# A change to a kernel

A Trainium2 kernel in raw Bass. Each change is traced through the code before it is run; then its result is given, and at the end why.

## The inputs

From the reference program:

~~~python
D_MODEL = 1024
BATCH = 1
SEQ = 256
DEPTH = 2
N_MEM = 256
EPS = 1e-6
A_WIDTH = D_MODEL // 2
A_CONV = 3
B_HEADS = 8
B_HEAD_DIM = D_MODEL // (2 * B_HEADS)
DILATED_PATTERN = ((128, 1), (512, 4), (2048, 16))
C_HEADS = 8
C_HEAD_DIM = D_MODEL // C_HEADS
C_CONV = 4
C_CHUNK = 64
X_HEADS = 4
X_HEAD_DIM = 64
D_FF = 2816
N_EXPERTS = 8
TOP_K = 2
D_FF_EXPERT = D_FF // 2
N_EVEN = (DEPTH + 1) // 2
N_ODD = DEPTH // 2
N_META = 16
BLOCK = 128
D_INNER = 2 * D_MODEL
SSD_HEAD_DIM = 64
SSD_HEADS = D_INNER // SSD_HEAD_DIM
SSD_GROUPS = 8
SSD_HEADS_PER_GROUP = SSD_HEADS // SSD_GROUPS
SSD_STATE = 128
CONV_WIDTH = 4
CONV_DIM = D_INNER + 2 * SSD_GROUPS * SSD_STATE
ATTN_HEAD_DIM = 64
ATTN_Q_HEADS = D_MODEL // ATTN_HEAD_DIM
ATTN_KV_HEADS = ATTN_Q_HEADS // 4
ATTN_REP = ATTN_Q_HEADS // ATTN_KV_HEADS
D_ATTN = ATTN_Q_HEADS * ATTN_HEAD_DIM
D_KV = ATTN_KV_HEADS * ATTN_HEAD_DIM
WINDOW = 128
ROPE_THETA = 10000.0
N_BRANCH = 2
D_FF_2 = 4 * D_MODEL
def setup_inputs(seed=0):
    out = dict(first_inputs(seed))
    for name, value in second_inputs(seed + 1).items():
        if name != "x":
            out[name + "_2"] = value
    return out
def setup_inputs(seed=0):
    import zlib
    import numpy as np
    out = dict(_drawn_inputs(seed))
    spreads = {}
    factors = {'norm_xattn': 8.0,
     'ev_k_norm': 2.894,
     'xa_q_norm': 2.935,
     'norm1_g_2': 3.955,
     'b_gate_2': 8.0,
     'conv_b_2': 8.0,
     'd_skip_2': 64.0,
     'ssd_norm_g_2': 5.996,
     'q_norm_g_2': 8.0,
     'k_norm_g_2': 8.0,
     'sinks_2': 26.243,
     'norm2_g_2': 2.953}
    for name, (base, spread) in spreads.items():
        noise = np.random.default_rng([zlib.crc32(name.encode()), seed]).standard_normal(out[name].shape)
        drawn = base * np.exp(spread * noise) if base else spread * noise
        out[name] = jnp.asarray(drawn.astype(out[name].dtype))
    for name, factor in factors.items():
        out[name] = (out[name] * factor).astype(out[name].dtype)
    return out
~~~

## The kernel

This version passes the check below. Parts that the changes do not touch are left out, as marked.

~~~python
from contextlib import ExitStack
import numpy as np
import concourse.bass as bass
from concourse import mybir
F32 = mybir.dt.float32
F32R = mybir.dt.float32r
U32 = mybir.dt.uint32
ALU = mybir.AluOpType
ACT = mybir.ActivationFunctionType
AX_X = mybir.AxisListType.X
P = 128
D = 1024
KD = D // P
SEQ = 256
EPS = 1e-6
# ... lines 16 to 19 left out
A_CONV = 3
D_FF = 2816
N_EXPERTS = 8
D_FFE = D_FF // 2
# ... lines 24 to 28 left out
N_META = 16
L2 = SEQ + N_META
# ... lines 31 to 34 left out
FF2 = 4 * D
CONV2 = 4
# ... lines 37 to 39 left out
SLOT = 2048
# ... lines 41 to 57 left out
        self.name, self.iters, self.slots, self.units, self.unit0 = name, iters, slots, units, unit0
        self.parts, self.part_end, self.last_part, self.first_used = 0, [], [0] * len(slots), []
        seen = set()
        for unit in units:
# ... lines 62 to 71 left out
    plan, order = {}, []
# ... lines 73 to 109 left out
        plan[name] = segs
# ... lines 111 to 114 left out
    for seg in order:
        looped = seg.iters > 1
        assert not looped or len(seg.slots) % RING == 0
        seg.unit_base, seg.part_base, seg.slot_base = units_before, parts_before, slots_before
        n, nu, npart = len(seg.slots), len(seg.units), seg.parts
        seg.ring = [(position + j) % RING for j in range(n)]
# ... lines 121 to 126 left out
        seg.dram_base = slots_before - reread
# ... lines 128 to 130 left out
        seen = list(fills)
        seg.full0, seg.full_step, seg.ring_free0, seg.split_free0 = [], [], [], []
# ... lines 133 to 157 left out
    for seg, after in zip(order, order[1:] + [None]):
        seg.after = after
        seg.split_cols = list(seg.slots)
# ... lines 161 to 167 left out
        s.ring, s.buf, s.full_step, s.split_cols = seg.ring, seg.buf, seg.full_step, seg.split_cols
# ... lines 169 to 171 left out
        s.unit_base = seg.unit_base + done * len(seg.units)
        s.part_base = seg.part_base + done * seg.parts
        s.slot_base = seg.slot_base + done * len(seg.slots)
        s.dram_base = seg.dram_base + done * len(seg.slots)
    a.after, b.after = b, seg.after
# ... lines 177 to 192 left out
    at, out = 0, {}
# ... lines 194 to 199 left out
        self.sem, self.base = sem, 0
    def at(self, n):
        return self.base + n
    def close(self, n):
        self.base += n
class Steps:
    def __init__(self, sem):
        self.sem, self.count = sem, 0
    def mark(self, ins):
        self.count += 1
        ins.then_inc(self.sem, 1)
        return self.count
    def link(self, eng, ins):
        eng.wait_ge(self.sem, self.mark(ins))
# ... lines 214 to 217 left out
        self.plan, self.order, self.n_slots = plan_stream()
# ... lines 219 to 224 left out
        self.part_done = self.sem("part_done")
        self.rounded = self.sem("slot_rounded")
        self.split = self.sem("slot_split")
        self.unit_free = self.sem("unit_free")
# ... lines 229 to 237 left out
        self.dve_steps = Steps(self.sem("dve_step"))
# ... lines 239 to 244 left out
        first = nc.lookup_mloc(self.router).addr + 4 * KD * N_EXPERTS
# ... lines 246 to 255 left out
        self.rstd = sb("rstd", [P, L2])
# ... lines 257 to 264 left out
        self.wh = [self.w_high[:, b, SHIFT:SHIFT + SLOT] for b in range(SPLITS)]
        self.wl = [self.w_low[:, b, SHIFT:SHIFT + SLOT] for b in range(SPLITS)]
# ... lines 267 to 269 left out
        self.ps = ctx.enter_context(nc.psum_tensor("ps", [P, 8, 512], F32))
    def sem(self, name):
        return self.ctx.enter_context(self.nc.semaphore(name))
    def counted(self, name):
        if name not in self.counts:
            self.counts[name] = Counted(self.sem(name))
        return self.counts[name]
    def par(self, name, first=0, n=1):
        at = self.par_at[name][0] + first
        return self.params[:, at:at + n]
    def par_dyn(self, name, first):
        return self.params[:, bass.ds(self.par_at[name][0] + first, 1)]
    def con(self, name, first=0, n=None, rows=P):
        at, size = self.con_at[name]
        return self.consts[0:rows, at + first:at + first + (size if n is None else n)]
# ... lines 285 to 303 left out
    def halves(self, T):
        v = self.act[:, 0:2 * KD * T].rearrange("p (i k t) -> p i k t", i=2, t=T)
        return v[:, 0], v[:, 1]
    def stage_end(self):
        self.stages += 1
        goal = 3 * self.stages
        for start in (self.block.tensor, self.block.scalar, self.block.vector):
            @start
            def _(eng):
                eng.drain().then_inc(self.stage_done, 1)
                eng.wait_ge(self.stage_done, goal)
# ... lines 315 to 320 left out
def at_dyn(view, first, n):
    return view[:, first:first + n] if isinstance(first, int) else view[:, bass.ds(first, n)]
def round_slot(p, act, seg, j, i):
    s = seg.ring[j]
    cols = seg.split_cols[j]
    act.wait_ge(p.full[s], i * seg.full_step[j] + seg.full0[j])
    if seg.split_free0[j] > 0:
        act.wait_ge(p.part_done, i * seg.parts + seg.split_free0[j])
    act.activation(p.split_of(seg)[0][seg.buf[j]][:, 0:cols], p.ring[:, s, 0:cols], ACT.Copy).then_inc(p.rounded, 1)
def rest_slot(p, dve, seg, j, i):
    s = seg.ring[j]
    cols = seg.split_cols[j]
    dve.wait_ge(p.rounded, i * len(seg.slots) + (seg.slot_base + j + 1))
    high, low = (half[seg.buf[j]][:, 0:cols] for half in p.split_of(seg))
    dve.tensor_tensor(low, p.ring[:, s, 0:cols], high.bitcast(F32),
                      ALU.subtract).then_inc(p.split, 1)
def next_slot(seg, j, i):
    if j + 1 < len(seg.slots):
        return seg, j + 1, i
    if seg.iters > 1:
        return seg, 0, i + 1
    return None if seg.after is None else (seg.after, 0, 0)
def same_buffers(seg, j, after):
# ... lines 344 to 358 stand in the diff
                        continue
                    number = seg.unit_base + j + 1
# ... lines 361 to 363 left out
                    for s in used:
                        b = seg.buf[s]
                        number = i * len(seg.slots) + (seg.slot_base + s + 1)
                        if s in seg.first_used[j]:
                            pe.wait_ge(p.rounded, number)
# ... lines 369 to 381 left out
                        mm.then_inc(p.part_done, 1)
            for i in range(seg.iters):
                body(i)
        pre_split = beside is not None and seg is p.plan[name][0]
# ... lines 386 to 392 stand in the diff
            beside()
        for unit_fn, split_fn, start in ((act_unit, round_slot, p.block.scalar), (dve_unit, rest_slot, p.block.vector)):
# ... lines 395 to 417 left out
def take_add(p, dst, T, per):
    def unit(dve, i, u, j, bank):
        out = at_dyn(dst, per * u, per)[:, :, 0:T]
        dve.tensor_tensor(out, bank, out, ALU.add).then_inc(p.unit_free, 1)
    return unit
# ... lines 423 to 429 stand in the diff
        act.activation(at_dyn(p.u, u, 1)[:, :, 0:T], at_dyn(src, u, 1)[:, :, 0:T], ACT.Square).then_inc(squares.sem, 1)
    def total():
        @p.block.gpsimd
        def _(pool):
            pool.wait_ge(squares.sem, squares.at(1))
            for k in range(1, KD - 1):
                pool.wait_ge(squares.sem, squares.at(k + 1))
                ins = pool.tensor_tensor(p.u[:, 0, 0:T], p.u[:, 0, 0:T], p.u[:, k, 0:T], ALU.add)
# ... lines 438 to 451 stand in the diff
    n = len(pairs)
    x_high, x_low = p.halves(T)
    sums, means, roots, normed, high, low = (p.counted(s) for s in ("sums_ready", "means_ready", "roots_ready", "normed", "high_ready", "low_ready"))
    @p.block.tensor
    def _(pe):
        keep_clock(p, pe, 19)
    @p.block.scalar
    def _(act):
        act.wait_ge(means.sem, means.at(1))
        act.activation(p.rstd[:, 0:T], p.rstd[:, 0:T], ACT.Sqrt).then_inc(roots.sem, 1)
        for c, ks in enumerate(pairs):
            act.wait_ge(normed.sem, normed.at(c + 1))
            act.activation(x_high[:, ks], p.u[:, ks, 0:T], ACT.Copy).then_inc(high.sem, 1)
    @p.block.vector
    def _(dve):
        dve.wait_ge(sums.sem, sums.at(1))
        dve.tensor_scalar(p.rstd[:, 0:T], p.ps[:, 7, 0:T], 1.0 / D, EPS, ALU.mult, ALU.add).then_inc(means.sem, 1)
        dve.wait_ge(roots.sem, roots.at(1))
        p.dve_steps.link(dve, dve.reciprocal(p.rstd[:, 0:T], p.rstd[:, 0:T]))
        for k in range(KD):
            ins = dve.scalar_tensor_tensor(p.u[:, k, 0:T], src[:, k, 0:T], p.par(gain, gain0 + k), p.rstd[:, 0:T], ALU.mult, ALU.mult)
            if k % 2:
                ins.then_inc(normed.sem, 1)
        for c, ks in enumerate(pairs):
            dve.wait_ge(high.sem, high.at(c + 1))
            dve.tensor_tensor(x_low[:, ks], p.u[:, ks, 0:T], x_high[:, ks].bitcast(F32), ALU.subtract).then_inc(low.sem, 1)
# ... lines 478 to 489 stand in the diff
        for c, chunk in enumerate(unit):
            for slot, k, col, xk, which in chunk[2 * part:2 * part + 2]:
                pe.matmul(p.ps[:, bank + c, 0:T], p.wh[b][:, col:col + P], x[0][:, xk, 0:T], start=(k == 0), stop=False)
    pe.wait_ge(p.split, seg.slot_base + s + 1)
    for c, chunk in enumerate(unit):
        for slot, k, col, xk, which in chunk:
            pe.matmul(p.ps[:, bank + c, 0:T], p.wl[b][:, col:col + P], x[0][:, xk, 0:T], start=False, stop=False)
    middle(pe)
    for part in range(KD // 2):
        pe.wait_ge(low.sem, low.at(part + 1 - KD // 2))
        for c, chunk in enumerate(unit):
# ... lines 501 to 503 left out
def unit_parts(p, pe, seg, bank, x, T, ready, done):
    unit = seg.units[0]
# ... lines 506 to 509 left out
    for part in range(KD // 2):
        ready(pe, part)
        for c, chunk in enumerate(unit):
# ... lines 513 to 517 left out
    for c, chunk in enumerate(unit):
        for slot, k, col, xk, which in chunk:
# ... lines 520 to 525 left out
    def _(pe):
        for g, (i, o, n, c0, m) in enumerate(groups):
            if g >= 4:
                pe.wait_ge(moved.sem, moved.at(g - 3))
            for c in range(m):
                mm = pe.transpose(p.ps[0:n, 4 + g % 4, c * P:(c + 1) * P], src[:, c0 + c, o:o + n], p.con("ident"))
            mm.then_inc(turned.sem, 1)
    @p.block.scalar
    def _(act):
        for g, (i, o, n, c0, m) in enumerate(groups):
            act.wait_ge(turned.sem, turned.at(g + 1))
            act.activation(dst[0:n, i, c0 * P:(c0 + m) * P], p.ps[0:n, 4 + g % 4, 0:m * P], ACT.Copy).then_inc(moved.sem, 1)
# ... lines 538 to 541 left out
    T = SEQ
    x_high, x_low = p.halves(T)
    sq = p.u[:, :, 0:T]
    turned, moved, squares, sums, means, roots, normed, high = (p.counted(s) for s in (
        "turned", "moved", "squares_ready", "sums_ready", "means_ready", "roots_ready", "normed", "high_ready"))
# ... lines 547 to 612 left out
    q, k, v, v_mem, v_tok, gains, q_scale, fill, conv, cat, at = work
# ... lines 614 to 616 left out
    T = SEQ
    seg = p.plan["open"][0]
    N = len(seg.units)
    mem_sq, at = p.area(at, KD, T)
    mem_n, at = p.area(at, 2, 2, T)
    sq = p.work[:, 0:8 * T].rearrange("p (b k t) -> p b k t", b=4, k=2)
    rstd = p.rstd[:, 0:T]
    squares, sums, means, roots, normed, high, low = (p.counted(s) for s in (
        "squares_ready", "sums_ready", "means_ready", "roots_ready", "normed", "high_ready", "low_ready"))
# ... lines 626 to 736 left out
def opening_attention(p, q, k, v_mem, v_tok, gains, q_scale, fill, conv, cat, split, at):
    T = SEQ
    seg, opened, after = p.plan["fill"][0], p.plan["open"][0], p.plan["ev_out"][0]
    HEADS = 2
    steps = [(hp, t) for hp in range(B_HEADS // HEADS) for t in range(2)]
    probs, at = p.area(at, 4, HEADS, T)
    turned_p, at = p.area(at, 3, HEADS * 2 * P)
    turned_p = turned_p.rearrange("p b (h n t) -> p b h n t", h=HEADS, n=2)
    small, at = p.area(at, 4, 4, HEADS)
    rows, at = p.area(at, T)
    rows = rows[0:16]
    picks = turned_p.rearrange("p b h n t -> p (b h n t)")[0:16, 0:16 * 64]
    sq = p.work[:, 0:8 * T].rearrange("p (b k t) -> p b k t", b=4, k=2)
    N, U = len(steps), len(seg.units)
# ... lines 751 to 753 left out
    high, v_turned, v_taken = p.counted("high_ready"), p.counted("v_turned"), p.counted("v_taken")
    sums, means, roots, inverse, spread, k_ok = (p.counted(s) for s in (
        "sums_ready", "means_ready", "roots_ready", "inverse_ready", "spread_ready", "keys_ready"))
    gated, first_tap, cat_high, cat_low, ready = (p.counted(s) for s in ("conv_product_ready", "first_tap_ready", "cat_high", "cat_low", "gains_ready"))
    PRE = 2
    gc, xc, padded = fill[:, 0:4], fill[:, 4:8], conv
# ... lines 760 to 765 left out
    def _(pool):
        pool.wait_ge(p.unit_free, seg.unit_base + 4)
        p.pool_steps.link(pool, pool.memset(padded[:, :, 0:A_CONV - 1], 0.0))
        pool.tensor_tensor(padded[:, :, A_CONV - 1:], gc, xc, ALU.mult).then_inc(gated.sem, 1)
# ... lines 770 to 816 left out
        for part in range(4):
# ... lines 818 to 824 left out
        for part in range(2):
# ... lines 826 to 849 left out
        unit_high(p, pe, after, 0, SCORE, split, T, part=slice(6, 8), begin=4)
# ... lines 851 to 917 left out
        mark, sem = p.dve_steps.mark, p.dve_steps.sem
# ... lines 919 to 1016 left out
def residual_high(p, act, seg, j, gain, g0, src=None):
    src = p.h1 if src is None else src
    T = src.shape[-1]
    high, squares = p.counted("residual_high"), p.counted("residual_squares")
    act.wait_ge(p.unit_free, seg.unit_base + j + 1)
    for c in (2 * j, 2 * j + 1):
        ins = act.activation(p.halves(T)[0][:, c], src[:, c, 0:T], ACT.Copy, scale=p.par(gain, g0 + c))
    ins.then_inc(high.sem, 1)
    act.activation(p.u[:, 2 * j:2 * j + 2, 0:T], src[:, 2 * j:2 * j + 2, 0:T], ACT.Square).then_inc(squares.sem, 1)
def residual_low(p, dve, j, gain, g0, src=None):
    src = p.h1 if src is None else src
    T = src.shape[-1]
    high, low = p.counted("residual_high"), p.counted("residual_low")
    dve.wait_ge(high.sem, high.at(j + 1))
    x_high, x_low = p.halves(T)
    for c in (2 * j, 2 * j + 1):
        ins = dve.scalar_tensor_tensor(x_low[:, c], src[:, c, 0:T], p.par(gain, g0 + c), x_high[:, c].bitcast(F32), ALU.mult, ALU.subtract)
# ... lines 1034 to 1037 left out
def cross_attention(p, layer, late=None):
    T, X = SEQ, X_HEADS
    q_seg, o_seg = p.plan[f"xa_q{layer}"][0], p.plan[f"xa_o{layer}"][0]
    at = p.a0 + 12032
    q, at = p.area(at, 2, T)
    q_sq, at = p.area(at, 2, T)
    probs, at = p.area(at, X, 2, T)
    turned_p, at = p.area(at, X, 2, T)
    out, at = p.split_area(at, 2, T)
    small, at = p.area(at, 5, X, 2)
    q_scale, at = p.area(at, 2, X)
    spare, at = p.area(at, 4)
# ... lines 1050 to 1215 left out
    def _(act):
        act.wait_ge(means.sem, means.at(1))
        act.activation(r, r, ACT.Sqrt).then_inc(roots.sem, 1)
    @p.block.vector
    def _(dve):
        dve.wait_ge(sums.sem, sums.at(1))
        dve.tensor_scalar(r, p.ps[:, ROWS_BANK, 0:SEQ], 1.0 / D, EPS, ALU.mult, ALU.add).then_inc(means.sem, 1)
        dve.wait_ge(roots.sem, roots.at(1))
        dve.reciprocal(r, r).then_inc(inverse.sem, 1)
        dve.wait_ge(inverse.sem, inverse.at(1))
# ... lines 1226 to 1247 left out
def hidden_low(p, chunks, per):
    low = p.counted("low_ready")
    def before(pe, i, j, n):
        if i == 0 and j == 0 and n % per == 0:
            pe.wait_ge(low.sem, low.at((n - chunks) // per + 1))
    return before
def dense_ffn(p):
    T, kt = SEQ, D_FF // P
    hidden, at = p.split_area(p.a0, kt, T)
# ... lines 1257 to 1260 left out
    act_part, dve_part, act_late, dve_late = gated_hidden(p, gate, silu, prod, first.unit_base, lambda part, u, j: at_dyn(hidden[part], u, 1)[:, 0])
    gemm(p, "ff_gu", [p.halves(T)], T, lambda act, i, u, j, bank: act_part(act, u, j), lambda dve, i, u, j, bank: dve_part(dve, u, u, j, bank),
         [(s, kt) for s in ("gate_scaled", "gate_ready", "product_ready", "high_ready", "low_ready")],
         lead_parts=(lambda pe, part: residual_parts(p, pe, part), lambda pe: row_sums(p, pe)), beside=lambda: row_roots(p),
         act_late=act_late, dve_late=dve_late)
    for name in ("sums_ready", "means_ready", "roots_ready", "inverse_ready"):
        p.counted(name).close(1)
    square, total = unit_squares(p, p.h1, p.plan["ff_down"][0], T)
    gemm(p, "ff_down", [hidden], T, act_unit=square, dve_unit=take_add(p, p.h1, T, 1), before=hidden_low(p, kt, 1))
    total()
def conv_silu(p, name, dst, T, weights, w0, n_chunks, bias, b0, units, at):
# ... lines 1272 to 1284 stand in the diff
                ins = act.activation(acc[:, b + c], bank[:, c], ACT.Copy, scale=w)
            else:
                ins = act.activation(acc[:, b + c], bank[:, c], ACT.Identity, scale=w, bias=p.par_dyn(bias, 2 * u + (b0 + c)))
        ins.then_inc(p.unit_free, 1)
    def act_late(act, u, j):
        b = 2 * (j % 2)
        act.wait_ge(step.sem, 6 * u + step.at(6))
        act.activation(at_dyn(dst, 2 * u, 2)[:, :, 0:T], acc[:, b:b + 2], ACT.Silu).then_inc(conved.sem, 1)
    def dve_unit(dve, i, u, j, bank):
        b = 2 * (j % 2)
        dve.wait_ge(p.unit_free, u + (unit_base + 1))
        for t in range(3):
            for c in range(2):
                if t:
# ... lines 1299 to 1305 stand in the diff
    x = norm(p, p.h1, "norm_mix", KD, T)
    (x,) = x
# ... lines 1308 to 1319 left out
    padded, _ = p.area(p.a0 + 24 * T + 3 * M * n, 4, T + 3)
    acc, _ = p.area(p.a0 + 24 * T + 2 * M * n, 4, T)
    pair, at_t = p.area(at, 2, H, 2)
# ... lines 1323 to 1330 left out
    sq = p.work[:, 0:8 * T].rearrange("p (b c t) -> p b c t", b=4, c=2)
# ... lines 1332 to 1336 left out
    S, _ = p.area(at_s, H, n)
# ... lines 1338 to 1349 left out
    U = len(seg.units)
    CONV, LAST = 12, U - 1
# ... lines 1352 to 1617 left out
        def square(j):
            if j >= 4:
                act.wait_ge(ssk_ok.sem, ssk_ok.at(1))
            act.wait_ge(conved.sem, conved.at(j + 1))
            act.activation(sq[:, j % 4], raw[:, 2 * j:2 * j + 2], ACT.Square).then_inc(squared.sem, 1)
# ... lines 1623 to 1886 left out
    def _(dve):
        link = p.dve_steps.link
        dve.wait_ge(ready.sem, ready.at(1))
        link(dve, dve.tensor_scalar(t[0], bank, bias, None, ALU.add))
        link(dve, dve.tensor_scalar(t[1], t[0], -1.0, None, ALU.mult))
        dve.tensor_tensor(t[1], t[0], t[1], ALU.min).then_inc(args.sem, 1)
        dve.wait_ge(tables.sem, tables.at(1))
        dve.tensor_scalar(t[2], t[1], 1.0, None, ALU.add).then_inc(args.sem, 1)
# ... lines 1895 to 1904 left out
    def _(act):
        act.wait_ge(ready.sem, ready.at(1))
        act.activation(na, a_log, ACT.Exp)
        act.wait_ge(args.sem, args.at(1))
        act.activation(t[1], t[1], ACT.Exp).then_inc(tables.sem, 1)
        act.wait_ge(args.sem, args.at(2))
        act.activation(t[3], t[2], ACT.Ln).then_inc(tables.sem, 1)
# ... lines 1912 to 1915 left out
def expert_areas(p):
# ... lines 1917 to 1919 left out
    hidden, at = p.split_area(at, D_FFE // P, P)
# ... lines 1921 to 1926 left out
TOKEN_GROUPS = ((0, 0, 0, 4), (0, 1, 0, 5), (1, 0, 0, 2), (1, 1, 0, 3), (0, 0, 4, 6), (0, 1, 4, 7), (1, 0, 4, 4), (1, 1, 4, 5))
def token_copies(p, act, u):
    h_tok = expert_areas(p)[0]
    turned, moved = p.counted("turned"), p.counted("moved")
    for g in ((), (), (0, 1), (2, 3, 4, 5, 6, 7))[u]:
        half, t, c0, bank = TOKEN_GROUPS[g]
        act.wait_ge(turned.sem, turned.at(g + 1))
        act.activation(h_tok[half][:, t, c0 * P:(c0 + 4) * P], p.ps[:, bank, :], ACT.Copy).then_inc(moved.sem, 1)
def moe(p):
# ... lines 1936 to 1942 stand in the diff
    silu, at = p.area(at, 2, 256)
    ohT = p.arena_r[:, at:at + 2 * T].rearrange("p (e t) -> p e t", t=T)
# ... lines 1945 to 1960 left out
    spare, at = p.area(at, 4)
    assert at <= p.third
    by_choice = lambda v: v.rearrange("p (t c) e -> p t c e", c=2)
    logits, masked, counted, totals_in, tokens, sums, means, roots, gaps, exps, weighed, placed = (p.counted(s) for s in (
        "logits_ready", "choice_ready", "ranks_ready", "totals_taken", "turned", "sums_ready", "means_ready", "roots_ready", "logit_gaps_ready",
        "router_exp_ready", "weights_ready", "slots_ready"))
    moved, gathered, x_high, x_low, rows_raw, rows_ok = (p.counted(s) for s in (
# ... lines 1968 to 1983 left out
    def _(pool):
        pool.wait_ge(p.params_loaded, 16)
        cleared = p.counted("corner_cleared")
        pool.wait_ge(cleared.sem, cleared.at(0))
        pool.tensor_tensor(p.router[:], p.par("router", 0, KD * E).rearrange("p (k e) -> p k e", e=E),
                           p.par("norm_ffn", KD, KD)[:, :, None].to_broadcast([P, KD, E]), ALU.mult).then_inc(router_ok.sem, 1)
    @p.block.tensor
    def _(pe):
# ... lines 1992 to 2177 left out
        evicted(N - 1, 6)
        for s in range(4):
# ... lines 2180 to 2190 stand in the diff
            act.wait_ge(p.part_done, seg.part_base + TILE_SLOTS * t + j + 1)
        def gate(t, u):
# ... lines 2193 to 2196 left out
            act.activation(silu[:, u % 2, 0:n], p.ps[:, u % 2, 0:n], ACT.Silu, scale=rows_of(t)[:, 0:1]).then_inc(gated.sem, 1)
        def hidden_high(t, u):
            c = width(u) // P
            act.wait_ge(turned.sem, turned.at(6 * t + u + 1))
            act.activation(hidden[0][:, 2 * u:2 * u + c], p.ps[:, 6 + u % 2, 0:c * P].rearrange("p (c t) -> p c t", t=P), ACT.Copy).then_inc(high.sem, 1)
# ... lines 2202 to 2225 left out
        for t in range(N):
            q, e = t // 2, t % 2
            for j in range(TILE_SLOTS):
# ... lines 2229 to 2246 left out
                if 1 <= n <= LAST - 3:
                    round_slot(p, act, *next_slot(seg, n + 1, 0))
# ... lines 2249 to 2256 stand in the diff
        link = p.dve_steps.link
        def gate(t, u):
# ... lines 2259 to 2261 left out
        def hidden_low(t, u):
            c = width(u) // P
            dve.wait_ge(high.sem, high.at(6 * t + u + 1))
            cs = slice(2 * u, 2 * u + c)
            dve.tensor_tensor(hidden[1][:, cs], p.ps[:, 6 + u % 2, 0:c * P].rearrange("p (c t) -> p c t", t=P), hidden[0][:, cs].bitcast(F32),
                              ALU.subtract).then_inc(low.sem, 1)
        def output_low(t):
            dve.wait_ge(y_ok.sem, y_ok.at(t + 1))
            halves = lambda v: v[:, t % 2].rearrange("p (b d) -> p b d", b=2)
# ... lines 2271 to 2347 left out
        for t in range(N):
            q, e = t // 2, t % 2
            for j in range(TILE_SLOTS):
# ... lines 2351 to 2370 left out
                if 1 <= n <= LAST - 3:
                    rest_slot(p, dve, *next_slot(seg, n + 1, 0))
                if (t, j) in later:
                    later[t, j]()
# ... lines 2375 to 2386 stand in the diff
    if j >= 18:
        return "gate", j - 14
    g = (j - 2) // 2
# ... lines 2390 to 2403 stand in the diff
    dt, acum = rows[0:H, 0], rows[0:H, 1]
    tmp, _ = p.area(at_q + 8 * T + 16, 5, T)
    t = [tmp[0:H, 0], dt, tmp[0:H, 1], tmp[0:H, 2], tmp[0:H, 3]]
    na = tmp[0:H, 4, 0:1]
    def small_rows(pe):
# ... lines 2409 to 2412 left out
    def decays():
        softplus.extend(softplus_rows(p, p.ps[0:H, 7, 0:T], p.par("dt_bias", l)[0:H], p.par("a_log", l)[0:H], t, na))
    def decay_sums(dve):
        p.dve_steps.link(dve, dve.tensor_scalar(t[0], dt, na, -1.0, ALU.mult, ALU.mult))
# ... lines 2417 to 2423 stand in the diff
    rest.unit0 = middle.unit0 + middle.iters * len(rest.units)
    earlier, last = split_segment(rest, 1)
# ... lines 2426 to 2431 stand in the diff
    e0 = early[:, 6 * H:6 * H + H * N_META].rearrange("p (h t) -> p h t", t=N_META)
    ddec0 = early[:, 6 * H + H * N_META:7 * H + H * N_META]
    tri = early[:, 7 * H + H * N_META:]
    M, W, A_META, COLS = N_META, SSD_R * SSD_P, 5, 6
# ... lines 2436 to 2443 left out
    mix_seg, seen = p.plan[f"mix{l}"][0], []
# ... lines 2445 to 2453 left out
    def take_meta(dve, g, j):
# ... lines 2455 to 2458 left out
        src = heads(p.ps[0:M, A_META, 0:W])
        ins = dve.tensor_tensor(heads(xdec0[0:M]), src, wide(ddec0[0:M, hs]), ALU.mult)
        if not skip:
            dve.tensor_tensor(heads(xdt0[0:M]), src, wide(cols[0:M, 0, 0, hs]), ALU.mult)
            cb = p.ps[0:M, A_META, 3 * P:3 * P + M][:, None, :].to_broadcast([M, SSD_R, M])
            ins = dve.tensor_tensor(mt0[0:M], e0[0:M, hs], cb, ALU.mult)
# ... lines 2465 to 2471 stand in the diff
                pe.transpose(p.ps[0:m, COLS, ci * 64:ci * 64 + H], dt[:, o:o + m], p.con("ident", n=H, rows=H))
# ... lines 2473 to 2478 left out
    def act_late(act, u, j):
# ... lines 2480 to 2486 left out
    def dve_unit(dve, i, u, j, bank):
# ... lines 2488 to 2503 left out
        if u == 5:
# ... lines 2505 to 2511 stand in the diff
    y_split, _ = p.split_area(p.a0 + 16 * T, 16, S)
# ... lines 2513 to 2518 left out
    split, _ = p.split_area(p.a0 + 16 * T, 8, S)
# ... lines 2520 to 2522 left out
def unit_high(p, pe, seg, j, bank, x, T, first=0, part=slice(None), cs=(0, 1), apart=True, begin=0):
    unit = seg.units[j]
# ... lines 2525 to 2547 left out
def mix(p, l, x, xs, rows, q, kv, gates, y_split, v_tok, k_turned, q_scale, skip, at, spare, early):
    T, S = L2, L2 - skip
    H, R, G, W = SSD_HEADS, SSD_R, SSD_GROUPS, SSD_R * SSD_P
    seg = p.plan[f"mix{l}"][0]
    N, M = len(seg.units), N_META
# ... lines 2553 to 2579 left out
    A_FULL, A_META, Y, ST = 4, 5, 6, 7
# ... lines 2581 to 2616 left out
        def pair(i):
            if i == 0:
                return kv[:, 0:2], turned, 0
            return q[:, 2 * i - 2:2 * i, skip:T], turned[:, :, 0:S], skip
# ... lines 2621 to 2971 left out
def attention_down(p, l, q, kv, k_turned, v_tok, q_scale, skip, x, gates, S, at):
# ... lines 2973 to 2983 left out
    N, U = len(steps), len(seg.units)
# ... lines 2985 to 3165 left out
    def _(pe):
        x = p.halves(S)
        pe.wait_ge(moved.sem, moved.base)
        unit_high(p, pe, down, 0, bank(0), x, S, part=slice(6, 8))
        unit_low(p, pe, down, 0, bank(0), x, S)
        for j in range(1, N):
            unit_high(p, pe, down, j, bank(j), x, S)
            unit_low(p, pe, down, j, bank(j), x, S)
        pe.wait_ge(low.sem, low.at(N - 1))
        unit_high(p, pe, out, 0, bank(0), split, S, part=slice(0, 6))
        pe.wait_ge(low.sem, low.at(N))
        unit_high(p, pe, out, 0, bank(0), split, S, part=slice(6, 8))
        unit_low(p, pe, out, 0, bank(0), split, S)
        for j in range(1, N):
            unit_high(p, pe, out, j, bank(j), split, S)
            unit_low(p, pe, out, j, bank(j), split, S)
    @p.block.scalar
    def _(act):
        for j in range(N):
            round_slot(p, act, *next_slot(down, j, 0))
            act.wait_ge(merged.sem, merged.at(j + 1))
            act.activation(split[0][:, 2 * j:2 * j + 2], gates[:, 2 * j:2 * j + 2], ACT.Copy).then_inc(high.sem, 1)
        for j in range(N):
            round_slot(p, act, *next_slot(out, j, 0))
            if j:
                residual_high(p, act, out, j - 1, "norm2", KD * l, h)
        residual_high(p, act, out, N - 1, "norm2", KD * l, h)
# ... lines 3193 to 3213 left out
    def _(pool):
        total = p.u[:, 0:2, 0:S]
        pool.wait_ge(squares.sem, squares.at(1))
        for j in range(1, N):
            pool.wait_ge(squares.sem, squares.at(j + 1))
            ins = pool.tensor_tensor(total, total, p.u[:, 2 * j:2 * j + 2, 0:S], ALU.add)
            if j < N - 1:
                p.pool_steps.link(pool, ins)
        ins.then_inc(summed.sem, 1)
# ... lines 3223 to 3225 left out
def mlp_two(p, l):
# ... lines 3227 to 3245 left out
    def act_unit(act, i, u, j, bank):
# ... lines 3247 to 3250 left out
    def dve_unit(dve, i, u, j, bank):
# ... lines 3252 to 3256 left out
    gemm(p, f"up{l}", [p.halves(T)], T, act_unit, dve_unit, [("squares_ready", 16), ("high_ready", 16), ("low_ready", 16)], before=before,
         lead_parts=(lambda pe, part: residual_parts(p, pe, part), lambda pe: None),
         pair=lambda j: 1 - j % 2)
    @p.block.vector
    def _(dve):
        dve.wait_ge(sums.sem, sums.at(1))
        dve.tensor_scalar(r2, p.ps[:, 7, 0:T], 1.0 / D, EPS, ALU.mult, ALU.add).then_inc(means.sem, 1)
        dve.wait_ge(means.sem, means.at(1))
        p.dve_steps.link(dve, dve.reciprocal(r2, r2))
    def dve_down(dve, i, u, j, bank):
        out = at_dyn(h, u, 1)[:, :, 0:T]
        dve.tensor_tensor(back[:, j % 2], bank[:, 0], r2, ALU.mult).then_inc(scaled.sem, 1)
        dve.wait_ge(scaled.sem, u + scaled.at(1))
# ... lines 3270 to 3279 stand in the diff
        p.gc_rows = nc.dram_tensor("gc_rows", (2 * C_HEADS, DELTA_CHUNK), F32).ap()
        p.key_rows = [nc.dram_tensor(f"key_rows{l}", (KV_HEADS, L2), F32).ap() for l in range(2)]
# ... lines 3282 to 3286 left out
        conv, _ = p.area(p.a0, 4, SEQ + A_CONV - 1)
# ... lines 3288 to 3306 left out
        def _(sp):
# ... lines 3308 to 3324 left out
            for seg in p.order[1:]:
                def body(i):
                    n = len(seg.slots)
                    for j, cols in enumerate(seg.slots):
# ... lines 3329 to 3336 left out
                        if seg.ring_free0[j] > 0:
                            sp.wait_ge(p.split, i * n + seg.ring_free0[j])
                        index = expert * TILE_SLOTS + (seg.dram_base + part) if overflow else i * n + (seg.dram_base + j)
                        src = weights[index] if isinstance(index, int) else weights[bass.ds(index, 1)].rearrange("a p c -> (a p) c")
                        sp.dma_start(p.ring[:, s, 0:cols], src[:, 0:cols]).then_inc(p.full[s], 16)
                repeat(sp, seg.iters, body)
        opening(p, tok_in, mem_in, meta_tok, (mem_x0, mem_x1), memory,
# ... lines 3344 to 3357 stand in the diff
        def _(sp):
            sp.wait_ge(p.stage_done, 3 * p.stages)
            sp.dma_start(out[0].rearrange("(i p) d -> p i d", p=P), res).then_inc(p.stored, 16)
            sp.wait_ge(p.stored, 16)
# ... lines 3362 to 3514 left out
~~~

## The check

Each version is built for the chip and then run in the instruction-level simulator with its race detector on. The run must end, and the outputs must be finite and agree with the reference within bounds. A version can fail by a data race, a semaphore race, a deadlock, NaN or inf, wrong values, a read of memory that it has not written, or a refusal by the build. The simulator fills memory that was never written with NaN and refuses most reads of bytes that still belong to an earlier tile.

## Change 1, to the kernel above

~~~diff
--- before.py
+++ after.py
@@ -344,15 +344,16 @@
     several = len(seg.slots) == 1 and seg.parts > 1
     return several or seg.buf[j] == after[0].buf[after[1]]
 def gemm(p, name, xs, T, act_unit=None, dve_unit=None, signals=(), pair=lambda j: j % 2, before=None,
-         act_late=None, dve_late=None, beside=None, first=0, lead=None, lead_parts=None, late_across=False):
+         act_late=None, dve_late=None, beside=None, first=0, lead=None, lead_parts=None, late_across=False, led=1):
     for seg in p.plan[name]:
         nu = len(seg.units)
         @p.block.tensor
         def _(pe):
             def body(i):
                 for j, unit in enumerate(seg.units):
-                    if lead is not None and seg is p.plan[name][0] and i == 0 and j == 0:
-                        unit_lead(p, pe, seg, 2 * pair(0), xs[0], T, lead)
+                    if lead is not None and seg is p.plan[name][0] and i == 0 and j < led:
+                        if j == led - 1:
+                            unit_lead(p, pe, seg, 2 * pair(j), xs[0], T, lead, j)
                         continue
                     if lead_parts is not None and seg is p.plan[name][0] and i == 0 and j == 0:
                         unit_parts(p, pe, seg, 2 * pair(0), xs[0], T, *lead_parts)
@@ -386,7 +387,7 @@
         if pre_split:
             assert seg.iters == 1
             after = next_slot(seg, 0, 0)
-            for split_fn, start in ((round_slot, p.block.scalar), (rest_slot, p.block.vector)):
+            for split_fn, start in ((round_slot, p.block.scalar), (rest_slot, p.block.vector))[0:0 if led > 1 else 2]:
                 @start
                 def _(eng):
                     split_fn(p, eng, *after)
@@ -423,7 +424,77 @@
 def keep_clock(p, pe, n, bank=6):
     for _ in range(n):
         pe.matmul(p.ps[:, bank, 0:P], p.con("ones"), p.con("ones"), start=True, stop=True)
-def unit_squares(p, src, seg, T):
+def raw_high(p, act, src, gain, g0, c):
+    scale = p.par(gain, g0 + c) if isinstance(c, int) else p.par_dyn(gain, c + g0)
+    act.activation(at_dyn(p.halves(L2)[0], c, 1), at_dyn(src, c, 1), ACT.Copy, scale=scale).then_inc(p.counted("residual_high").sem, 1)
+def raw_low(p, dve, src, gain, g0, c):
+    high, low = p.counted("residual_high"), p.counted("residual_low")
+    x_high, x_low = p.halves(L2)
+    scale = p.par(gain, g0 + c) if isinstance(c, int) else p.par_dyn(gain, c + g0)
+    dve.wait_ge(high.sem, c + high.at(1))
+    dve.scalar_tensor_tensor(at_dyn(x_low, c, 1), at_dyn(src, c, 1), scale, at_dyn(x_high, c, 1).bitcast(F32), ALU.mult, ALU.subtract).then_inc(low.sem, 1)
+def raw_unit(p, pe, seg, x, T, sums, first):
+    unit = seg.units[0]
+    (s,) = seg.first_used[0]
+    b = seg.buf[s]
+    high, low = p.counted("residual_high"), p.counted("residual_low")
+    pe.wait_ge(p.unit_free, seg.unit_base - 1)
+    pe.wait_ge(p.rounded, seg.slot_base + s + 1)
+    def part(n, half, ready):
+        pe.wait_ge(ready.sem, ready.at(2 * n + 2))
+        for c, chunk in enumerate(unit):
+            for slot, k, col, xk, which in chunk[2 * n:2 * n + 2]:
+                pe.matmul(p.ps[:, c, 0:T], p.wh[b][:, col:col + P], x[half][:, xk, 0:T], start=(k == 0 and half == 0), stop=False)
+    for n in range(first):
+        part(n, 0, high)
+    sums(pe)
+    for n in range(min(first, 3)):
+        part(n, 1, low)
+    for n in range(first, 4):
+        part(n, 0, high)
+    for n in range(min(first, 3), 4):
+        part(n, 1, low)
+    pe.wait_ge(p.split, seg.slot_base + s + 1)
+    for c, chunk in enumerate(unit):
+        for slot, k, col, xk, which in chunk:
+            mm = pe.matmul(p.ps[:, c, 0:T], p.wl[b][:, col:col + P], x[0][:, xk, 0:T], start=False, stop=(k == KD - 1))
+    mm.then_inc(p.part_done, 1)
+def norm_behind(p, src, gain, gain0, T, seg, bank, lows, scale_first):
+    pairs = [slice(k, k + 2) for k in range(0, KD, 2)]
+    n = len(pairs)
+    x_high, x_low = p.halves(T)
+    r = p.rstd[:, 0:T]
+    sums, means, roots, normed, high, low = (p.counted(s) for s in ("sums_ready", "means_ready", "roots_ready", "normed", "high_ready", "low_ready"))
+    after = next_slot(seg, 0, 0)
+    @p.block.scalar
+    def _(act):
+        act.wait_ge(means.sem, means.at(1))
+        act.activation(r, r, ACT.Sqrt).then_inc(roots.sem, 1)
+        round_slot(p, act, *after)
+        act.wait_ge(p.part_done, seg.part_base + 1)
+        for c, ks in enumerate(pairs):
+            act.wait_ge(normed.sem, normed.at(c + 1))
+            act.activation(x_high[:, ks], p.u[:, ks, 0:T], ACT.Copy).then_inc(high.sem, 1)
+    @p.block.vector
+    def _(dve):
+        dve.wait_ge(sums.sem, sums.at(1))
+        dve.tensor_scalar(r, p.ps[:, bank, 0:T], 1.0 / D, EPS, ALU.mult, ALU.add).then_inc(means.sem, 1)
+        lows(dve)
+        dve.wait_ge(roots.sem, roots.at(1))
+        p.dve_steps.link(dve, dve.reciprocal(r, r))
+        for k in range(KD):
+            ins = dve.scalar_tensor_tensor(p.u[:, k, 0:T], src[:, k, 0:T], p.par(gain, gain0 + k), r, ALU.mult, ALU.mult)
+            if k % 2:
+                ins.then_inc(normed.sem, 1)
+        scale_first(dve)
+        rest_slot(p, dve, *after)
+        for c, ks in enumerate(pairs):
+            dve.wait_ge(high.sem, high.at(c + 1))
+            dve.tensor_tensor(x_low[:, ks], p.u[:, ks, 0:T], x_high[:, ks].bitcast(F32), ALU.subtract).then_inc(low.sem, 1)
+    for s, m in ((sums, 1), (means, 1), (roots, 1), (normed, n), (high, n), (low, n)):
+        s.close(m)
+    return [(x_high, x_low)]
+def unit_squares(p, src, seg, T, apart=False):
     squares, summed = p.counted("squares_ready"), p.counted("sums_taken")
     def act_unit(act, i, u, j, bank):
         act.wait_ge(p.unit_free, u + (seg.unit_base + 1))
@@ -438,14 +509,17 @@
                 if k < KD - 2:
                     p.pool_steps.link(pool, ins)
             ins.then_inc(summed.sem, 1)
-        @p.block.tensor
-        def _(pe):
-            pe.wait_ge(summed.sem, summed.at(1))
-            pe.matmul(p.ps[:, 7, 0:T], p.con("ones"), p.u[:, 0, 0:T], start=True, stop=False)
-            pe.wait_ge(squares.sem, squares.at(KD))
-            pe.matmul(p.ps[:, 7, 0:T], p.con("ones"), p.u[:, KD - 1, 0:T], start=False, stop=True).then_inc(p.counted("sums_ready").sem, 1)
+        in_one, last_square = summed.at(1), squares.at(KD)
+        def product(pe, bank=7):
+            pe.wait_ge(summed.sem, in_one)
+            pe.matmul(p.ps[:, bank, 0:T], p.con("ones"), p.u[:, 0, 0:T], start=True, stop=False)
+            pe.wait_ge(squares.sem, last_square)
+            pe.matmul(p.ps[:, bank, 0:T], p.con("ones"), p.u[:, KD - 1, 0:T], start=False, stop=True).then_inc(p.counted("sums_ready").sem, 1)
+        if not apart:
+            p.block.tensor(product)
         squares.close(KD)
         summed.close(1)
+        return product
     return act_unit, total
 def norm(p, src, gain, gain0, T):
     pairs = [slice(k, k + 2) for k in range(0, KD, 2)]
@@ -478,12 +552,12 @@
     for s, m in ((sums, 1), (means, 1), (roots, 1), (normed, n), (high, n), (low, n)):
         s.close(m)
     return [(x_high, x_low)]
-def unit_lead(p, pe, seg, bank, x, T, middle):
-    unit = seg.units[0]
-    (s,) = seg.first_used[0]
+def unit_lead(p, pe, seg, bank, x, T, middle, j=0):
+    unit = seg.units[j]
+    (s,) = seg.first_used[j]
     b = seg.buf[s]
     high, low = p.counted("high_ready"), p.counted("low_ready")
-    pe.wait_ge(p.unit_free, seg.unit_base - 1)
+    pe.wait_ge(p.unit_free, seg.unit_base + j - 1)
     pe.wait_ge(p.rounded, seg.slot_base + s + 1)
     for part in range(KD // 2):
         pe.wait_ge(high.sem, high.at(part + 1 - KD // 2))
@@ -1272,13 +1346,23 @@
     padded, at = p.area(at, 4, T + 3)
     acc, at = p.area(at, 4, T)
     step, conved = p.counted("conv_step"), p.counted("conv_done")
-    unit_base = p.plan[name][0].unit_base
+    first = p.plan[name][0]
+    unit_base = first.unit_base
+    scaled = []
     @p.block.vector
     def _(dve):
         p.dve_steps.link(dve, dve.memset(padded[:, :, 0:3], 0.0))
+    def scale_first(dve):
+        r = p.rstd[:, 0:T][:, None, :].to_broadcast([P, 2, T])
+        dve.wait_ge(p.part_done, first.part_base + 1)
+        scaled.append(p.dve_steps.mark(dve.tensor_tensor(padded[:, 0:2, 3:3 + T], p.ps[:, 0:2, 0:T], r, ALU.mult)))
     def act_unit(act, i, u, j, bank):
         b = 2 * (j % 2)
-        act.activation(padded[:, b:b + 2, 3:3 + T], bank, ACT.Copy)
+        if isinstance(u, int) and u == 0:
+            act.wait_ge(p.dve_steps.sem, scaled[0])
+            bank = padded[:, 0:2, 3:3 + T]
+        else:
+            act.activation(padded[:, b:b + 2, 3:3 + T], bank, ACT.Copy)
         for c in range(2):
             w = p.par_dyn(weights, 2 * u + (w0 + 3 * n_chunks + c))
             if bias is None:
@@ -1299,7 +1383,7 @@
                     dve.wait_ge(step.sem, 6 * u + step.at(2 * t + c - 1))
                 w = p.par_dyn(weights, 2 * u + (w0 + t * n_chunks + c))
                 dve.scalar_tensor_tensor(acc[:, b + c], padded[:, b + c, t:t + T], w, acc[:, b + c], ALU.mult, ALU.add).then_inc(step.sem, 1)
-    return dict(act_unit=act_unit, dve_unit=dve_unit, signals=[("conv_step", 6 * units), ("conv_done", units)], act_late=act_late)
+    return dict(act_unit=act_unit, dve_unit=dve_unit, signals=[("conv_step", 6 * units), ("conv_done", units)], act_late=act_late, scale_first=scale_first)
 def layer_odd(p):
     T, H, M, n = SEQ, C_HEADS, 2 * C_HEADS, DELTA_CHUNK
     L, G = DELTA_LEVELS, 4
@@ -1936,7 +2020,7 @@
     T, E, N = SEQ, N_EXPERTS, EXPERT_TILES
     seg, before = p.plan["moe"][0], p.plan["xa_o1"][0]
     PAIRS = -(-N // 2)
-    LAST, LAST_BANKS = len(seg.slots), (4, 5, 6, 0)
+    LAST, LAST_BANKS = len(seg.slots), (4, 5, 6, 7)
     h_tok, xg1, hidden, y, oh = expert_areas(p)
     xg = [p.halves(SEQ), xg1]
     hid, at = p.area(0, 3, 256)
@@ -2180,11 +2264,6 @@
             back(s, 0, 1)
             back(s, 1, 0)
             back(s, 1, 1).then_inc(scattered.sem, 1)
-        for s in range(4):
-            pe.wait_ge(raw_sq.sem, raw_sq.at(s + 1))
-            for c in (2 * s, 2 * s + 1):
-                mm = pe.matmul(p.ps[:, 7, 0:L2], p.con("ones"), sq[:, c], start=(c == 0), stop=(c == KD - 1))
-        mm.then_inc(p.counted("sums_ready").sem, 1)
     @p.block.scalar
     def _(act):
         def finished(t, j):
@@ -2249,8 +2328,12 @@
                 if n == LAST - 1:
                     output_high(N - 1)
         round_slot(p, act, *next_slot(seg, LAST - 1, 0))
+        act.activation(spare[0:1, 3:4], p.con("ones", n=1, rows=1), ACT.Sqrt)
         for s in range(4):
             act.wait_ge(added.sem, added.at(4 * PAIRS - 3 + s))
+            for c in (2 * s, 2 * s + 1):
+                raw_high(p, act, p.h, "norm1", 0, c)
+        for s in range(4):
             act.activation(sq[:, 2 * s:2 * s + 2], p.h[:, 2 * s:2 * s + 2], ACT.Square).then_inc(raw_sq.sem, 1)
     @p.block.vector
     def _(dve):
@@ -2375,12 +2458,25 @@
         output_low(N - 1)
         for s in range(4):
             add_back(PAIRS - 1, s, LAST_BANKS[s])
+        for c in range(6):
+            raw_low(p, dve, p.h, "norm1", 0, c)
         rest_slot(p, dve, *next_slot(seg, LAST - 1, 0))
+    squares_at = [raw_sq.at(s + 1) for s in range(4)]
+    def squares_sum(pe, bank):
+        for s in range(4):
+            pe.wait_ge(raw_sq.sem, squares_at[s])
+            for c in (2 * s, 2 * s + 1):
+                mm = pe.matmul(p.ps[:, bank, 0:L2], p.con("ones"), sq[:, c], start=(c == 0), stop=(c == KD - 1))
+        mm.then_inc(p.counted("sums_ready").sem, 1)
+    def last_lows(dve):
+        for c in range(6, KD):
+            raw_low(p, dve, p.h, "norm1", 0, c)
     for c, m in ((logits, 1), (masked, 1), (counted, 2), (totals_in, 1), (tokens, 8), (moved, 8), (sums, 1), (means, 1), (roots, 1), (gaps, 1),
                  (exps, 1), (weighed, 2), (placed, PAIRS), (gathered, 8 * PAIRS), (x_high, 4 * PAIRS), (x_low, 4 * PAIRS), (rows_raw, PAIRS),
                  (rows_ok, PAIRS), (gated, 6 * N), (turned, 6 * N), (high, 6 * N), (low, 6 * N), (back_raw, PAIRS), (back_ok, PAIRS),
                  (y_ok, N), (scattered, 4 * PAIRS), (added, 4 * PAIRS), (router_ok, 1), (raw_sq, 4)):
         c.close(m)
+    return squares_sum, last_lows, 4
 def mix_unit(j):
     if j < 2:
         return "kv", j
@@ -2390,14 +2486,13 @@
     if j % 2:
         return "z", g
     return ("q", g) if g < 4 else ("gate", g - 4)
-def layer_two(p, l):
+def layer_two(p, l, opened):
     T = L2
     skip = N_META if l == 1 else 0
     S = T - skip
     xs, at = p.area(p.a0, 32, T)
     rows, at = p.area(at, 2, T)
     at_q = at
-    x = norm(p, p.h, "norm1", KD * l, T)
     small_ok = p.counted("small_ready")
     acum_ok = p.counted("acum_ready")
     H = SSD_HEADS
@@ -2417,7 +2512,6 @@
         for o, n in CHUNKS2:
             ins = dve.tensor_tensor_scan(acum[:, o:o + n], t[0][:, o:o + n], t[0][:, o:o + n], 0.0, ALU.add, ALU.bypass)
         ins.then_inc(acum_ok.sem, 1)
-    conv = conv_silu(p, f"xbc{l}", xs, T, "conv_w", l * CONV2 * 32, 32, "conv_b", l * 32, 16, at_q)
     first_round, rest = split_segment(p.plan[f"xbc{l}"][0], 1)
     rest.unit0 = len(rest.units)
     middle, rest = split_segment(rest, rest.iters - 2)
@@ -2426,6 +2520,14 @@
     earlier.unit0, last.unit0 = rest.unit0, rest.unit0 + len(rest.units)
     middle.after = earlier
     p.plan[f"xbc{l}"] = [first_round, middle, earlier, last]
+    sums_of, lows, sums_bank = opened
+    @p.block.tensor
+    def _(pe):
+        raw_unit(p, pe, first_round, p.halves(T), T, lambda pe: sums_of(pe, sums_bank), 4 if l == 0 else 3)
+    conv = conv_silu(p, f"xbc{l}", xs, T, "conv_w", l * CONV2 * 32, 32, "conv_b", l * 32, 16, at_q)
+    x = norm_behind(p, p.h, "norm1", KD * l, T, first_round, sums_bank, lows, conv.pop("scale_first"))
+    for name in ("residual_high", "residual_low"):
+        p.counted(name).close(KD)
     LAST_UNIT = last.unit0 + len(last.units) - 1
     early, _ = p.area(at_q + 2920, 3 * 2 * H + H * N_META + H + P)
     cols = early[:, 0:6 * H].rearrange("p (n s h) -> p n s h", n=3, s=2)
@@ -2465,7 +2567,7 @@
         ins.then_inc(meta_taken.sem, 1)
     def before(pe, i, j, n):
         seen.append(n)
-        unit = (seen.count(0) + 1) / 2
+        unit = (seen.count(0) + 3) / 2
         if n == 0 and unit == LAST_UNIT - 3:
             pe.wait_ge(acum_ok.sem, acum_ok.at(1))
             for ci, (o, m) in enumerate(CHUNKS2):
@@ -2505,7 +2607,7 @@
             softplus[1](dve)
         if u == 7:
             decay_sums(dve)
-    gemm(p, f"xbc{l}", x, T, late_across=True, **{**conv, "act_late": act_late, "dve_unit": dve_unit}, beside=decays, lead=small_rows, before=before)
+    gemm(p, f"xbc{l}", x, T, late_across=True, **{**conv, "act_late": act_late, "dve_unit": dve_unit}, beside=decays, lead=small_rows, before=before, led=2)
     q, at = p.area(p.a0 + 48 * T, 8, T)
     kv, at = p.area(at, 4, T)
     gates, at = p.area(at, 16, S)
@@ -3270,10 +3372,17 @@
         dve.tensor_tensor(out[:, 0], back[:, j % 2], out[:, 0], ALU.add).then_inc(p.unit_free, 1)
     for c in (summed, sums, means):
         c.close(1)
-    square, total = unit_squares(p, h, down, T) if l == 0 else (None, p.stage_end)
-    gemm(p, f"down{l}", [hidden], T, act_unit=square, dve_unit=dve_down, signals=[("gate_scaled", KD)], before=hidden_low(p, FF2 // P, 2),
-         pair=lambda j: 1 - j % 2)
-    total()
+    options = dict(dve_unit=dve_down, signals=[("gate_scaled", KD)], before=hidden_low(p, FF2 // P, 2))
+    if l == 1:
+        gemm(p, "down1", [hidden], T, pair=lambda j: 1 - j % 2, **options)
+        p.stage_end()
+        return None
+    square, total = unit_squares(p, h, down, T, apart=True)
+    def act_down(act, i, u, j, bank):
+        square(act, i, u, j, bank)
+        raw_high(p, act, h, "norm1", KD, u)
+    gemm(p, "down0", [hidden], T, act_unit=act_down, dve_late=lambda dve, u, j: raw_low(p, dve, h, "norm1", KD, u), pair=lambda j: 1 + j % 2, **options)
+    return total(), lambda dve: None, 7
 def build(nc, weights, params, consts, x, mem, meta, out):
     with ExitStack() as ctx:
         p = Program(nc, ctx)
@@ -3344,14 +3453,15 @@
                 (q, k, v, v_mem, v_tok, gains, q_scale, fill, conv, cat, at))
         stages = [
             lambda: cross_attention(p, 0), lambda: dense_ffn(p),
-            lambda: layer_odd(p), lambda: cross_attention(p, 1, lambda act, u: token_copies(p, act, u)), lambda: moe(p),
+            lambda: layer_odd(p), lambda: cross_attention(p, 1, lambda act, u: token_copies(p, act, u)),
         ]
         for stage in stages:
             stage()
+        opened = moe(p)
         p.a0 = 0
         for layer in range(2):
-            layer_two(p, layer)
-            mlp_two(p, layer)
+            layer_two(p, layer, opened)
+            opened = mlp_two(p, layer)
         res, _ = p.area(0, 2, D)
         to_tokens(p, p.h, KD, ((N_META, P), (N_META + P, P)), res)
         @p.block.sync
~~~

### Trace

1. Hunks in order.
- `gemm`: new `led`; units below `led` leave the PE body, only `led - 1` runs `unit_lead`; the pre-split loop is empty for `led > 1`.
- New `raw_high`, `raw_low`, `raw_unit`, `norm_behind`: `p.act` halves, banks 0 and 1, `residual_high/low`, `rstd`, `p.u`.
- `unit_squares`: the sums product can be returned, with a bank.
- `unit_lead`: index j.
- `conv_silu`: `scale_first` writes `padded[:, 0:2]`; ACT skips its copy for unit 0.
- `moe`: `LAST_BANKS` ends in 7; sums leave the PE block; Sqrt warm-up on `spare`; raw halves; returns a triple with bank 4.
- `layer_two`: conv and norm reordered, `before` count shifted, `led=2`.
- `mlp_two`: `down0` gets raw halves, banks 2 and 4; sums bank 7.
- `build`: passes `opened` along.

2. Does a unit vanish or run twice on PE? With `led=2`, j=0 only continues, and `raw_unit` writes `p.ps[:, c, 0:T]`, banks 0 and 1, the default pair for j=0. j=1 runs `unit_lead` at bank 2·1 = 2. Its wait is `seg.unit_base + j - 1` = unit_base, meaning every earlier-stage unit is evicted; that covers the user of banks 2 and 3. `raw_unit` keeps `unit_base - 1`. One `part_done` comes from `raw_unit`, so `part_base + 1` is met by unit 0 as before. Closed.

3. Who splits slot 1 now? `norm_behind` runs `round_slot(p, act, *after)` and `rest_slot(p, dve, *after)` with `after = next_slot(seg, 0, 0)`, seg being `first_round`, the same pair the emptied loop had. Each happens once, so `rounded` and `split` keep their counts. Slot 0 is rounded at the end of moe by `next_slot(seg, LAST - 1, 0)` and by the `down0` gemm for layer 1. Closed.

4. Accumulation in `raw_unit`. Layer 0, first=4: high parts 0..3, sums, low 0..2, an empty high range, low 3, then the `wl` products. Layer 1, first=3: high 0..2, sums, low 0..2, high 3, low 3. `start` is true only for k=0, half=0, once in each bank c. The Trainium skill's PSUM page says the first matmul of a group clears its whole bank's bits; chunks are in separate banks, and sums go to bank 4 or 7. No open group is cleared.

5. Can layer 0 deadlock? ACT: last `round_slot`, warm-up, four waits on `added` with eight `raw_high`, then four squares. DVE: four `add_back`, `raw_low` 0..5, `rest_slot`, conv memset, then wait for sums. PE: high up to 8, then raw_sq up to 4, both produced without PE's further help once the back matmuls are done. The sum increments `sums_ready`; DVE then runs `tensor_scalar`, `lows(dve)` for c=6,7, giving low = 8 for PE's part 3. PE's `split` wait is met by `rest_slot` before that. ACT waits `means`, takes Sqrt, rounds slot 1, then waits `part_done`. No cycle.

6. Layer 1: ACT `square` waits unit_free u+base+1, then `raw_high` on chunk u; DVE's late `raw_low` waits `c + high.at(1)`, which is u+1 above base. For u=0, 3, 7 the goals are 1, 4, 8, and eight increments come. The wait precedes nothing that ACT needs for the same u, since `unit_free` was incremented by `dve_down`. The dynamic scale is `par_dyn(gain, c + g0)`, chunk u+8, layer 1's gain. `residual_high/low` close by KD=8 after `raw_unit` and `norm_behind` are emitted. The earlier residual users must be closed already; `dense_ffn` shows no closing of them after `residual_parts`, so their close sits in omitted lines. Nothing printed contradicts it.

7. Is `p.act` overwritten while read? In down0 the only reader was up0, finished before down unit 0 is evicted. In moe the `xg` even buffer lies there, and its products precede the back matmuls that lead to `added`. Where `y` and `oh` lie is omitted. Later, ACT overwrites `x_high` after `part_done` base+1, hence after PE's raw reads, and after `normed`, which DVE issues behind its raw_low reads. DVE overwrites `x_low` behind `scale_first`, which itself waits for `part_done`. Closed on what is printed.

8. PSUM banks. Layer 0 sums in bank 4: squares start only after ACT has waited for all four `added`, so DVE has left banks 4..7. Bank 7 for s=3: its earlier transposes are read by `hidden_high` and `hidden_low`, whose results feed the products before the back step. Bank 0 is no longer a back bank, so `raw_unit` may begin while DVE reads 5, 6, 7. The skill makes any two engines in one bank and quadrant at once an error; PE in 0, 1 and DVE in 5..7 are apart. Layer 1: up0 odd units use 0, 1 and down0 uses 2 and 4. down0 j=0 waits for base-1, freeing bank 2; j=1's bank 4 is not an up bank. `raw_unit` in bank 0 begins after residual_high reaches 2, thus after down units 0 and 1. Bank 7 sums come after up0's `r2` read. Closed.

9. `scale_first`: out = raw × rstd. The raw product is W·(g·h) and rstd is per token on all partitions, so this equals the normalised product. The reciprocal is linked before. PSUM is a single input of a VectorE instruction, which the skill allows. ACT waits `scaled[0]`, recorded by `mark` before gemm is emitted; all `dve_steps` increments are DVE's. ACT's taps then read padded columns 3..274 and increment `unit_free`; unit 2's PE wait base+1 follows DVE's bank read transitively. `scale_first` is popped before `**conv`, so gemm gets no unknown keyword.

10. The memset of `padded[:, :, 0:3]` moved ahead of the wait on sums. Offset: 34·272 = 9248, stride 275. In layer 1 this may lie in `hidden`; DVE has by then evicted down unit 7, so PE is through. In layer 0 the back matmuls are through as well. ACT's squares into `sq` are not ordered with the memset; the definition of `sq` is omitted, so overlap cannot be shown. `norm_behind` writes `p.u` only after sums, whichever place `sq` has.

11. `tmp` for softplus begins at at_q+2192; padded and acc end at 1100+1088 = 2188. No overlap with the earlier-written padded.

12. `before` count: the first traced unit is now 2; count 1 gives (1+3)/2 = 2, the second pass 2.5, unit 3 gives 3. The old form gave 1 for unit 1. Consistent, so the transposes at LAST_UNIT-3 remain. `small_rows` writes bank 7 in unit 1 after high_ready, hence after DVE read the sums there.

13. `product` captures `in_one` and `last_square` before the closes; `p.block.tensor(product)` still uses bank 7 for dense_ffn. `total()` returns it, and `sums_of(pe, sums_bank)` matches both signatures. Layer 1's mlp returns None, unused afterwards.

14. Weighing: every printed wait count agrees, the raw halves are protected in both directions, and banks are disjoint. The riskiest access is the early overwrite of `x_high` and `x_low`, closed by `act.wait_ge(p.part_done, seg.part_base + 1)` and the same wait in `scale_first`. The remaining doubt is the early memset against moe's omitted areas. The forecast is a pass.

Verdict before the run: it passes the check (chance of passing: 75 in 100).

### Result

The version passed the check. It also gave the right result on a Trainium2 chip.

## Why change 1 passed

A near version deadlocked:

~~~text
DeadlockException: Deadlock detected!
simulate(): machine quiescent with 15 timeline(s) still parked — deadlock:
  Core 0: ACT waits for DVE, DVE waits for PE, PE waits for ACT.
  The program has branches, so an instruction said to be still to come may never run.
  Core 0: ACT is stuck at I-15752 (Activation, kernel.py:2555): meta_operands_taken (Sem237) is 0 and must be >= 1. 
~~~

From that version to this one:

~~~diff
--- before.py
+++ after.py
@@ -2568,5 +2568,5 @@
     def before(pe, i, j, n):
         seen.append(n)
-        unit = (seen.count(0) + 1) / 2
+        unit = (seen.count(0) + 3) / 2
         if n == 0 and unit == LAST_UNIT - 3:
             pe.wait_ge(acum_ok.sem, acum_ok.at(1))
~~~

`before` places its PE work by a label computed from how many times it has been called with `n == 0`, not from the unit index. In `gemm`, when `lead` is given, every unit with `j < led` in the first pass of the first segment ends in `continue`, so it never calls `before`. With `led=2`, units 0 and 1 are skipped. The first call is for unit 2, and `unit = (seen.count(0) + 3) / 2` gives (1+3)/2 = 2, then 2.5 on the second pass, then 3 for unit 3. The kernel before the change skipped only unit 0, so its `+ 1` gave (1+1)/2 = 1 for unit 1, which was right there.

The near version kept `+ 1` with `led=2`. Unit 2 was then labelled 1, so each label came one unit late. The transposes guarded by `unit == LAST_UNIT - 3` moved to unit LAST_UNIT - 2, and no call on the last unit could carry the label LAST_UNIT.

The message reports the cycle: ACT waits for DVE, DVE for PE, PE for ACT, with `meta_operands_taken` at 0 where 1 is needed. That count presumably comes from `take_meta`, which reads the PE's products in `A_META`. Likely those products were late or missing relative to ACT's and DVE's schedules, which follow the true `u`. The remaining hooks and ACT's wait are in left-out lines, so the exact link is likely only. The deciding rule comes from the code: the offset must match the number of led units.

The trace in hindsight. The forecast was right. Step 12 decided it: it recounted the label as 2, 2.5, 3 and compared it with the old 1 for unit 1. It did not say what a stale offset would cause, and the hooks beyond the transposes are left out. Steps 3, 6, 7, 8, 10 and 12 rested partly on left-out lines: the slot 0 rounding, the earlier close of `residual_high` and `residual_low`, the places of `y`, `oh` and `sq`, and the two-pass count. The simulator pass shows no race reported for step 10's early memset and no failed wait from step 6's counters; the chip run gave the right result.

To carry over. When a change takes more units out of a loop whose callback numbers units by counting its own calls, recompute that number for the first remaining unit and check that each equality on it still fires at the intended unit.
